# A change to a kernel

A Trainium2 kernel in Tile. Each change is traced through the code before it is run; then its result is given, and at the end why.

## The inputs

From the reference program:

~~~python
D_MODEL = 1024
BATCH = 1
SEQ = 1024
DEPTH = 2
CHUNK = 64
PAST_CHUNKS = 8
BAND = (PAST_CHUNKS + 1) * CHUNK
PAD = PAST_CHUNKS * CHUNK
N_LAYERS_A = DEPTH // 2
N_LAYERS_B = DEPTH - N_LAYERS_A
HEAD_DIM = 64
A_HEADS = D_MODEL // HEAD_DIM
A_WIDTH = A_HEADS * HEAD_DIM
MAX_REL = 128
B_HEADS = D_MODEL // (2 * HEAD_DIM)
B_WIDTH = B_HEADS * 2 * HEAD_DIM
ROT_DIM = HEAD_DIM // 4
ROPE_THETA = 500000.0
Q_BLOCK = 128
RMS_EPS = 1e-6
NEG_INF = -1e30
kernel_name = "yoco_chunked_relpos_diff_attention_trunk"
_drawn_inputs = setup_inputs
def setup_inputs(seed: int = 0) -> dict:
    key = jax.random.key(seed)
    ks = jax.random.split(key, 20)
    f32 = jnp.float32
    nrm = lambda k, shp, s: jax.random.normal(k, shp, f32) * s
    x = jax.random.normal(ks[0], (BATCH, SEQ, D_MODEL), f32)
    offset = jax.random.randint(ks[1], (BATCH, 1), 0, 64, dtype=jnp.int32) * CHUNK
    positions = (offset + jnp.arange(SEQ, dtype=jnp.int32)[None, :]).astype(jnp.int32)
    return {
        "x": x,
        "positions": positions,
        "a_norm_pre": 1.0 + nrm(ks[2], (N_LAYERS_A, D_MODEL), 0.01),
        "a_w_in": nrm(ks[3], (N_LAYERS_A, D_MODEL, 4 * A_WIDTH), D_MODEL ** -0.5),
        "a_rel_bias": nrm(ks[4], (N_LAYERS_A, A_HEADS, 2 * MAX_REL + 1), 0.5),
        "a_w_out": nrm(ks[5], (N_LAYERS_A, A_WIDTH, D_MODEL), A_WIDTH ** -0.5),
        "a_norm_post": 1.0 + nrm(ks[6], (N_LAYERS_A, D_MODEL), 0.01),
        "kv_norm": 1.0 + nrm(ks[7], (D_MODEL,), 0.01),
        "kv_w": nrm(ks[8], (D_MODEL, 2 * B_WIDTH), D_MODEL ** -0.5),
        "b_norm_pre": 1.0 + nrm(ks[9], (N_LAYERS_B, D_MODEL), 0.01),
        "b_w_in": nrm(ks[10], (N_LAYERS_B, D_MODEL, 2 * B_WIDTH), D_MODEL ** -0.5),
        "b_lambda_q1": nrm(ks[11], (N_LAYERS_B, HEAD_DIM), 0.1),
        "b_lambda_k1": nrm(ks[12], (N_LAYERS_B, HEAD_DIM), 0.1),
        "b_lambda_q2": nrm(ks[13], (N_LAYERS_B, HEAD_DIM), 0.1),
        "b_lambda_k2": nrm(ks[14], (N_LAYERS_B, HEAD_DIM), 0.1),
        "b_subln": 1.0 + nrm(ks[15], (N_LAYERS_B, 2 * HEAD_DIM), 0.01),
        "b_w_out": nrm(ks[16], (N_LAYERS_B, B_WIDTH, D_MODEL), B_WIDTH ** -0.5),
        "b_norm_post": 1.0 + nrm(ks[17], (N_LAYERS_B, D_MODEL), 0.01),
    }
def setup_inputs(seed=0):
    import zlib
    import numpy as np
    out = dict(_drawn_inputs(seed))
    spreads = {}
    factors = {'a_norm_pre': 3.009,
     'a_norm_post': 5.557,
     'kv_norm': 7.52,
     'b_norm_pre': 7.511,
     'b_subln': 8.0,
     'b_norm_post': 8.0}
    for name, (base, spread) in spreads.items():
        noise = np.random.default_rng([zlib.crc32(name.encode()), seed]).standard_normal(out[name].shape)
        drawn = base * np.exp(spread * noise) if base else spread * noise
        out[name] = __import__('jax').numpy.asarray(drawn.astype(out[name].dtype))
    for name, factor in factors.items():
        out[name] = (out[name] * factor).astype(out[name].dtype)
    return out
~~~

## The kernel

This version passes the check below.

~~~python
import heapq
import math
from collections import defaultdict
from contextlib import ExitStack
import concourse.bass as bass
import concourse.tile as tile
from concourse import mybir
from concourse.masks import make_identity
from concourse._compat import with_exitstack
F32 = mybir.dt.float32
F32R = mybir.dt.float32r
BF16 = mybir.dt.bfloat16
I32 = mybir.dt.int32
AF = mybir.ActivationFunctionType
ALU = mybir.AluOpType
AX = mybir.AxisListType
PSUM = bass.MemoryType.PSUM
DRAM = bass.MemoryType.DRAM
S = 1024
D = 1024
P = 128
NT = S // P
NC = D // P
AH = 16
NREL = 257
EPS = 1e-6
NEG = -1.0e30
BIG = 3.0e38
LAM_INIT = 0.8 - 0.6 * math.exp(-0.3 * 1)
INV2PI = 1.0 / (2.0 * math.pi)
RMAGIC = 12582912.0
def _split_two_pi(bits, n):
    out, rem = [], 2.0 * math.pi
    for k in range(n):
        e = math.floor(math.log2(abs(rem)))
        q = 2.0 ** (e - bits + 1)
        c = math.floor(rem / q) * q
        out.append(c)
        rem -= c
    out.append(rem)
    return out
TWO_PI_PARTS = _split_two_pi(11, 3)
def bcast_rows(ap, n):
    return ap.broadcast_to([P, n])
class Ticks:
    def __init__(self):
        self.pos = self.seq = 0
        self.pre = defaultdict(list)
        self.post = defaultdict(list)
        self.filler = None
    def at(self, t, fn):
        self.pre[max(t, self.pos)].append(fn)
    def after(self, t, fn):
        self._put(max(t, self.pos), fn, 1)
    def later(self, k, fn, rank=1):
        self._put(self.pos + k, fn, rank)
    def _put(self, t, fn, rank):
        self.seq += 1
        heapq.heappush(self.post[t], (rank, self.seq, fn))
    def tick(self, n):
        todo = self.pre[self.pos]
        while todo:
            todo.pop(0)()
        more = False
        if self.filler is not None:
            for _ in range(n):
                if next(self.filler, self) is self:
                    self.filler = None
                    break
            more = self.filler is not None
        todo = self.post[self.pos]
        while todo:
            heapq.heappop(todo)[2]()
        self.pos += 1
        return more
    def run(self, n, per):
        for _ in range(n):
            self.tick(per)
    def drain(self, per):
        while self.tick(per):
            pass
@with_exitstack
def trunk(ctx, tc, x, positions, a_norm_pre, a_w_in, a_rel_rev, a_w_out, a_norm_post,
          kv_norm, kv_w, b_norm_pre, b_w_in, lq1, lk1, lq2, lk2, b_subln, b_w_out,
          b_norm_post, rope_freq, rope_sign, out):
    nc = tc.nc
    V, A, G, T = nc.vector, nc.scalar, nc.gpsimd, nc.tensor
    dma = nc.sync.dma_start
    adma = nc.scalar.dma_start
    K = Ticks()
    x2 = x[0]
    o2 = out[0]
    w_in_a = a_w_in[0].rearrange("(c p) n -> p c n", p=P)
    w_out_a = a_w_out[0].rearrange("(c p) n -> p c n", p=P)
    w_kv = kv_w.rearrange("(c p) n -> p c n", p=P)
    w_in_b = b_w_in[0].rearrange("(c p) n -> p c n", p=P)
    w_out_b = b_w_out[0].rearrange("(c p) n -> p c n", p=P)
    rel = a_rel_rev[0]
    cp = ctx.enter_context(tc.tile_pool(name="const", bufs=1))
    mp = ctx.enter_context(tc.tile_pool(name="main", bufs=2))
    dp = ctx.enter_context(tc.tile_pool(name="scratch", bufs=1, space=DRAM))
    psS = ctx.enter_context(tc.tile_pool(name="psS", bufs=1, space=PSUM))
    psP = ctx.enter_context(tc.tile_pool(name="psP", bufs=3, space=PSUM))
    psT = ctx.enter_context(tc.tile_pool(name="psT", bufs=2, space=PSUM))
    psV = ctx.enter_context(tc.tile_pool(name="psV", bufs=1, space=PSUM))
    bias_t = [dp.tile([NT + 1, P, 640], F32, name=f"bias_t{h}") for h in range(AH)]
    rev = dp.tile([AH, 383], F32, name="rev")
    skew = [dp.tile([P * 383], F32, name=f"skew{h}") for h in range(AH)]
    otA = [dp.tile([D, 256], F32, name=f"otA{p}") for p in range(4)]
    otB = [dp.tile([D, 256], F32, name=f"otB{p}") for p in range(4)]
    hsc = [dp.tile([P, D], F32, name=f"hsc{t}") for t in range(NT)]
    trig = dp.tile([2, P, S], F32, name="trig")
    R1 = cp.tile([P, 16, 1024], F32R, name="R1")
    R2 = cp.tile([P, 16, 1024], F32R, name="R2")
    ident = cp.tile([P, P], F32, name="ident")
    mhalf = cp.tile([P, 1], F32, name="mhalf")
    mone = cp.tile([P, 1], F32, name="mone")
    halfpi = cp.tile([P, 1], F32, name="halfpi")
    def st():
        return mp.tile([P, 1], F32, tag="st", name="st", bufs=20)
    def acc_tile():
        return psP.tile([P, 512], F32, tag="pp", name="acc")
    def tp_tile():
        return psT.tile([P, 512], F32, tag="tp", name="tp")
    def av_tile():
        return psV.tile([P, 512], F32, tag="av", name="av")
    def inverse(a):
        r = st()
        G.tensor_tensor(out=r, in0=a, in1=mone, op=ALU.pow)
        return r
    def rstd_of(sums, n):
        r = st()
        if len(sums) == 2:
            G.tensor_scalar(out=r, in0=sums[0], scalar1=sums[1], scalar2=1.0 / n, op0=ALU.add, op1=ALU.mult)
            G.tensor_scalar(out=r, in0=r, scalar1=1.0, scalar2=EPS, op0=ALU.mult, op1=ALU.add)
        else:
            G.tensor_scalar(out=r, in0=sums[0], scalar1=1.0 / n, scalar2=EPS, op0=ALU.mult, op1=ALU.add)
        G.tensor_tensor(out=r, in0=r, in1=mhalf, op=ALU.pow)
        return r
    def sumsq(src, dump):
        ss = st()
        A.activation(dump, src, AF.Square, accum_out=ss)
        return ss
    def hi_of(src, hi):
        A.copy(out=hi, in_=src)
    def lo_of(src, hi, lo):
        V.tensor_tensor(out=lo, in0=src, in1=hi.bitcast(F32), op=ALU.subtract)
    def w_dma(view, cols):
        w = mp.tile([P, NC, P], F32, tag="wst", name="wst", bufs=2)
        ins = adma(out=w, in_=view[:, :, cols:cols + P])
        return w, ins
    def w_split(w, gain):
        hi = mp.tile([P, NC, P], F32R, tag="whi", name="whi", bufs=2)
        lo = mp.tile([P, NC, P], F32R, tag="wlo", name="wlo", bufs=2)
        if gain is None:
            G.tensor_scalar(out=hi, in0=w, scalar1=1.0, scalar2=1.0, op0=ALU.mult, op1=ALU.mult)
            K.later(1, lambda: lo_of(w, hi, lo), 2)
        else:
            G.tensor_tensor(out=w, in0=w, in1=gain.unsqueeze(2).broadcast_to([P, NC, P]), op=ALU.mult)
            K.later(2, lambda: hi_of(w, hi))
            K.later(3, lambda: lo_of(w, hi, lo), 2)
        return hi, lo
    class Weights:
        def __init__(self, specs):
            self.specs, self.raw, self.cut, self.loads = specs, {}, {}, []
        def load(self, k):
            if k < len(self.specs):
                self.raw[k], ins = w_dma(*self.specs[k][:2])
                self.loads.append(ins)
        def split(self, k):
            self.load(k + 1)
            self.cut[k] = w_split(self.raw[k], self.specs[k][2])
    def mm_group(w, xT):
        hi, lo = w
        acc = acc_tile()
        for c in range(NC):
            T.matmul(acc, lhsT=hi[:, c, :], rhs=xT(0, c), start=(c == 0), stop=False)
            yield acc
            T.matmul(acc, lhsT=hi[:, c, :], rhs=xT(1, c), start=False, stop=False)
            yield acc
            T.matmul(acc, lhsT=lo[:, c, :], rhs=xT(0, c), start=False, stop=(c == NC - 1))
            yield acc
    ORDER = ((0, 0), (1, 0), (0, 1), (1, 1), (2, 0), (3, 0), (2, 1), (3, 1))
    def proj_stream(W, xT, done):
        seq = [(u, kind, half) for u in range(8) for kind, half in ORDER]
        for n, (u, kind, half) in enumerate(seq):
            m = 0
            for acc in mm_group(W.cut[4 * u + kind], xT(half)):
                m += 1
                if m == 2 and n + 1 < len(seq):
                    k = 4 * seq[n + 1][0] + seq[n + 1][1]
                    if k not in W.cut:
                        W.split(k)
                if m == 24:
                    done(u, kind, half, acc)
                yield
    pcol = cp.tile([P, 8], I32, name="pcol")
    p0 = cp.tile([P, 1], I32, name="p0")
    dma(out=pcol, in_=positions.rearrange("o (p j) -> p (o j)", j=8))
    adma(out=p0, in_=positions[:, 0:1].broadcast_to([P, 1]))
    xts = {}
    def x_load(t):
        if t < 3:
            xts[t] = mp.tile([P, D], F32, tag="h", name="xt", bufs=3)
        elif t == 3:
            xts[t] = mp.tile([P, NC, P], F32, tag="wlo", name="xt", bufs=2).rearrange("p c n -> p (c n)")
        elif t < 7:
            xts[t] = lp.tile([P, D], F32, tag="s", name="xt", bufs=4)
        else:
            xts[t] = lp.tile([P, D], F32, tag="bb", name="xt", bufs=3)
        dma(out=xts[t], in_=x2[t * P:(t + 1) * P, :])
    x_load(0)
    gbc = mp.tile([P, D], F32, tag="gbc", name="gbc", bufs=1)
    dma(out=gbc, in_=a_norm_pre.broadcast_to([P, D]))
    for t in range(1, 4):
        x_load(t)
    WA = Weights([(w_in_a, kc * D + u * P, None) for u in range(8) for kc in (1, 0, 2, 3)])
    make_identity(nc, ident)
    ctx.enter_context(tc.manual_schedule())
    G.memset(mhalf, -0.5)
    G.memset(mone, -1.0)
    G.memset(halfpi, 0.5 * math.pi)
    xr = {}
    def x_rstd(t):
        return rstd_of([sumsq(xts[t], R2[:, 10 + t % 2, :])], D)
    frame = cp.tile([P, 8], I32, name="frame")
    G.iota(frame, pattern=[[1, 8]], base=0, channel_multiplier=8)
    ph = cp.tile([P, 8], I32, name="ph")
    pl = cp.tile([P, 8], I32, name="pl")
    p0h = cp.tile([P, 2], I32, name="p0h")
    dh = cp.tile([P, 8], F32, name="dh")
    dl = cp.tile([P, 8], F32, name="dl")
    p0f = cp.tile([P, 2], F32, name="p0f")
    fr = cp.tile([P, 8], F32, name="fr")
    dev = cp.tile([P, 1], F32, name="dev")
    V.tensor_scalar(out=ph, in0=pcol, scalar1=16, scalar2=None, op0=ALU.arith_shift_right)
    V.tensor_scalar(out=pl, in0=pcol, scalar1=65535, scalar2=None, op0=ALU.bitwise_and)
    V.tensor_scalar(out=p0h[:, 0:1], in0=p0, scalar1=16, scalar2=None, op0=ALU.arith_shift_right)
    V.tensor_scalar(out=p0h[:, 1:2], in0=p0, scalar1=65535, scalar2=None, op0=ALU.bitwise_and)
    V.tensor_copy(out=p0f, in_=p0h)
    V.tensor_copy(out=fr, in_=frame)
    V.tensor_copy(out=dh, in_=ph)
    V.tensor_copy(out=dl, in_=pl)
    V.tensor_scalar(out=dh, in0=dh, scalar1=p0f[:, 0:1], scalar2=65536.0, op0=ALU.subtract, op1=ALU.mult)
    V.scalar_tensor_tensor(out=dl, in0=dl, scalar=p0f[:, 1:2], in1=fr, op0=ALU.subtract, op1=ALU.subtract)
    V.tensor_tensor(out=dl, in0=dl, in1=dh, op=ALU.add)
    V.tensor_tensor(out=dl, in0=dl, in1=dl, op=ALU.mult)
    V.tensor_reduce(out=dev, in_=dl, axis=AX.X, op=ALU.max)
    fps = tp_tile()
    T.transpose(fps[0:1, 0:P], dev, ident)
    flf = cp.tile([1, 1], F32, name="flf")
    fli = cp.tile([1, 1], I32, name="fli")
    V.tensor_reduce(out=flf, in_=fps[0:1, 0:P], axis=AX.X, op=ALU.max)
    V.tensor_scalar(out=flf, in0=flf, scalar1=1.0, scalar2=None, op0=ALU.min)
    V.tensor_copy(out=fli, in_=flf)
    for t in range(2):
        xr[t] = x_rstd(t)
        if t == 0:
            WA.load(0)
    flag = nc.values_load(fli[0:1, 0:1], min_val=0, max_val=1)
    with tc.tile_pool(name="general", bufs=1) as gp, tc.If(flag > 0):
        general_bias(nc, tc, gp, positions, rel, bias_t)
    lp = ctx.enter_context(tc.tile_pool(name="late", bufs=2))
    lsum = cp.tile([P, 2], F32, name="lsum")
    nlam = cp.tile([P, 1], F32, name="nlam")
    sub = cp.tile([P, 1], F32, name="sub")
    kvg = cp.tile([P, NC], F32, name="kvg")
    bng = cp.tile([P, NC], F32, name="bng")
    fq = cp.tile([P, 1], F32, name="fq")
    sg = cp.tile([P, 1], F32, name="sg")
    cells = {}
    def small_loads():
        lt = lp.tile([P, 512], F32, tag="g", name="lt", bufs=4)
        cells["lv"] = lv = lt[:, 0:256].rearrange("p (k n) -> p k n", n=64)
        cells["lprod"] = lt[:, 256:384].rearrange("p (k n) -> p k n", n=64)
        for k, a in enumerate((lq1, lk1, lq2, lk2)):
            dma(out=lv[:, k, :], in_=a.broadcast_to([P, 64]))
        dma(out=sub, in_=b_subln.rearrange("o p -> p o"))
        dma(out=kvg, in_=kv_norm.rearrange("(c p) -> p c", p=P))
        dma(out=bng, in_=b_norm_pre[0].rearrange("(c p) -> p c", p=P))
        dma(out=fq, in_=rope_freq)
        dma(out=sg, in_=rope_sign)
    def small_work():
        lv, lprod = cells["lv"], cells["lprod"]
        V.tensor_tensor(out=lprod, in0=lv[:, 0::2, :], in1=lv[:, 1::2, :], op=ALU.mult)
        V.tensor_reduce(out=lsum, in_=lprod, axis=AX.X, op=ALU.add)
        A.activation(lsum, lsum, AF.Exp)
        V.tensor_scalar(out=nlam, in0=lsum[:, 1:2], scalar1=lsum[:, 0:1], scalar2=-LAM_INIT,
                        op0=ALU.subtract, op1=ALU.add)
        V.tensor_scalar(out=sub, in0=sub, scalar1=0.5 * (1.0 - LAM_INIT), scalar2=None, op0=ALU.mult)
    def bias_table():
        rr_t = lp.tile([P, S], F32, tag="bb", name="rr_t", bufs=3)
        tabr, rr = rr_t[0:AH, 0:NREL], rr_t[0:AH, 512:512 + 383]
        dma(out=tabr, in_=rel)
        def fill():
            V.tensor_scalar(out=rr[:, 0:127], in0=tabr[:, 0:1].broadcast_to([AH, 127]), scalar1=8.0, scalar2=None,
                            op0=ALU.mult)
            V.tensor_scalar(out=rr[:, 127:383], in0=tabr[:, 0:256], scalar1=8.0, scalar2=None, op0=ALU.mult)
            dma(out=rev, in_=rr)
        K.later(6, fill)
    def bias_skew(h):
        dma(out=skew[h].rearrange("(o p x) -> o p x", o=1, x=383),
            in_=rev[h:h + 1].unsqueeze(1).broadcast_to([1, P, 383]))
    def bias_build(h, k):
        def part1():
            b = mp.tile([P, D], F32, tag="h", name="b", bufs=3)
            dma(out=b[:, 384:640], in_=skew[h][127:127 + P * 382].rearrange("(p x) -> p x", x=382)[:, 0:256])
            K.later(4, lambda: part2(b))
        def part2(b):
            V.tensor_copy(out=b[:, 0:384], in_=b[:, 384:385].broadcast_to([P, 384]))
            V.memset(b[64:128, 0:64], NEG)
            V.memset(b[0:64, 576:640], NEG)
            dma(out=bias_t[h][NT], in_=b[:, 0:640])
        K.later(k, lambda: bias_skew(h))
        K.later(k + 4, part1)
    def uT_dst(R, t):
        half, k = t // 4, (t % 4) * P
        return lambda hl, cg: R[:, half * 8 + cg * 4:half * 8 + cg * 4 + 4, hl * 512 + k:hl * 512 + k + P]
    def uT(R):
        return lambda half: lambda hl, c: R[:, half * 8 + c, hl * 512:(hl + 1) * 512]
    def transposed(u, cg, dst):
        pt = tp_tile()
        for k in range(4):
            c = cg * 4 + k
            T.transpose(pt[:, k * P:(k + 1) * P], u[:, c * P:(c + 1) * P], ident)
        pv = pt.rearrange("p (c n) -> p c n", n=P)
        K.later(0, lambda: hi_of(pv, dst(0, cg)))
        K.later(1, lambda: lo_of(pv, dst(0, cg), dst(1, cg)))
    def norm_in(t, k):
        def b():
            xt = xts[t]
            r = x_rstd(t) if t not in xr else xr[t]
            K.later(1, lambda: V.scalar_tensor_tensor(out=xt, in0=xt, scalar=r, in1=gbc,
                                                      op0=ALU.mult, op1=ALU.mult), 0)
            for cg in range(2):
                K.at(K.pos + 2 + cg, lambda cg=cg: transposed(xt, cg, uT_dst(R1, t)))
        K.after(k, b)
    def slots_of(R):
        def qq(half, head):
            return R[:, half * 8 + head, :].rearrange("p (l n) -> p l n", l=2)
        def ks(par, half):
            return R[:, par * 8 + 2 + half, :].rearrange("p (h n) -> p h n", h=2)
        def vv(par, half):
            return R[:, par * 8 + 4 + half, :].rearrange("p (b n) -> p b n", b=4)
        def pt(k):
            return R[:, 14 + k % 2, :].rearrange("p (l n) -> p l n", l=2)
        return qq, ks, vv, pt
    qqA, ksA, vvA, ptA = slots_of(R2)
    qqB, ksB, vvB, ptB = slots_of(R1)
    ptc = [0]
    def halves(m):
        return slice(64 * m, 64 * m + 64), slice(64 - 64 * m, 128 - 64 * m)
    def split_q(src, qq, half, k):
        def lo():
            for m in range(2):
                r, o = halves(m)
                q = qq(half, m)
                lo_of(src[r, :], q[r, 0, :], q[r, 1, :])
                dma(out=q[o].bitcast(F32), in_=q[r].bitcast(F32))
        def hi():
            for m in range(2):
                r, o = halves(m)
                hi_of(src[r, :], qq(half, m)[r, 0, :])
        K.later(k, hi)
        K.later(k + 1, lo)
    def split_k(src, kt, k):
        def hi():
            for m in range(2):
                r, o = halves(m)
                hi_of(src[r, :], kt[r, m, :])
        def lo():
            for m in range(2):
                r, o = halves(m)
                lo_of(src[r, :], kt[r, m, :], kt[o, m, :])
        K.later(k, hi)
        K.later(k + 1, lo)
    def v_tokens(acc, view, hi, lo):
        vt = lp.tile([P, 512], F32, tag="px", name="vt", bufs=3)
        K.later(0, lambda: A.copy(out=vt, in_=acc))
        def tr():
            pt = tp_tile()
            for b in range(4):
                T.transpose(pt[:, b * P:(b + 1) * P], vt[:, b * P:(b + 1) * P], ident)
            pv = view(pt)
            K.later(0, lambda: hi_of(pv, hi))
            K.later(1, lambda: lo_of(pv, hi, lo))
        K.at(K.pos + 2, tr)
    def gate(acc, gl):
        th = lp.tile([P, 512], F32, tag="px", name="th", bufs=3)
        g = lp.tile([P, 512], F32, tag="g", name="g", bufs=4)
        gl.append(g)
        K.later(0, lambda: A.activation(th, acc, AF.Tanh, scale=0.5))
        K.later(1, lambda: V.scalar_tensor_tensor(out=g, in0=th, scalar=1.0, in1=acc, op0=ALU.add, op1=ALU.mult))
    def store(dst, u, ot):
        dma(out=dst[u * P:(u + 1) * P, :], in_=ot)
        stored[dst.name] += 1
    gA = defaultdict(list)
    gB = defaultdict(list)
    def doneA(u, kind, half, acc):
        par = u % 2
        if kind == 0:
            split_k(acc, ksA(par, half), 0)
        elif kind == 2:
            v = vvA(par, half).rearrange("p b (h l n) -> p b h l n", h=2, l=2)
            v_tokens(acc, lambda pt: pt.rearrange("p (b h n) -> p b h n", b=4, h=2),
                     v[:, :, :, 0, :], v[:, :, :, 1, :])
        elif kind == 1:
            split_q(acc, qqA, half, 0)
        else:
            gate(acc, gA[u])
    def qk(qq, ksf, head, i, j0):
        sp = psS.tile([P, 1024], F32, tag="sp", name="sp")
        q = qq(i // 4, head)
        lo_c, hi_c = j0 * P, (i + 1) * P
        for kh in range(2):
            a, b = max(lo_c, kh * 512), min(hi_c, kh * 512 + 512)
            if a >= b:
                continue
            for l in range(2):
                T.matmul(sp[:, a:b], lhsT=q[:, l, (i % 4) * P:(i % 4 + 1) * P],
                         rhs=ksf(kh)[:, head, a - kh * 512:b - kh * 512],
                         start=(l == 0), stop=(l == 1))
        return sp[:, lo_c:hi_c]
    def scores(sp, add, w):
        s = lp.tile([P, 1024], F32, tag="s", name="s", bufs=4)
        mx = st()
        V.tensor_tensor_reduce(out=s[:, 0:w], in0=sp, in1=add, op0=ALU.add,
                               op1=ALU.min, scale=-0.125, scalar=BIG, accum_out=mx)
        return s, mx
    def expo(s, mx, w):
        sums = st()
        A.activation(s[:, 0:w], s[:, 0:w], AF.Exp, bias=mx, scale=-1.0, accum_out=sums)
        return sums
    def attA(u, base):
        par = u % 2
        for sidx in range(8):
            pr, hh = sidx // 2, sidx % 2
            attA_pair(u, par, pr, hh, base + 6 * sidx)
    avs = {}
    def attA_pair(u, par, pr, hh, t0):
        i0, i1 = 2 * pr, 2 * pr + 1
        sm = {}
        def head(i, t):
            j0 = max(0, i - 4)
            w = (i + 1 - j0) * P
            cell = {}
            def load():
                bt = lp.tile([P, 1024], F32, tag="bb", name="bt", bufs=3)
                dma(out=bt[:, 640 - w:640],
                    in_=bias_t[2 * u + hh][bass.ds(flag * (i - NT) + NT, 1)]
                    .rearrange("o p c -> (o p) c")[:, 640 - w:640])
                cell["b"] = bt
            def mm():
                cell["sp"] = qk(qqA, lambda kh: ksA(par, kh), hh, i, j0)
            def red():
                cell["s"], cell["mx"] = scores(cell["sp"], cell["b"][:, 640 - w:640], w)
                sm[i] = (cell["s"], j0)
            def ex():
                sums = expo(cell["s"], cell["mx"], w)
                r = inverse(sums)
                s = cell["s"]
                G.tensor_scalar(out=s[:, 0:w], in0=s[:, 0:w], scalar1=r, scalar2=0.5,
                                op0=ALU.mult, op1=ALU.mult)
            K.after(t - 6, load)
            K.at(t, mm)
            K.after(t, red)
            K.after(t + 1, ex)
        head(i0, t0)
        head(i1, t0 + 3)
        a0, a1 = max(0, i0 - 4), max(0, i1 - 4)
        units = [(j, (i0, i1)) for j in range(a1, i0 + 1)]
        if a0 < a1:
            units.append((a0, (i0,)))
        units.append((i1, (i1,)))
        groups, cur = [], []
        for un in units:
            if sum(len(z[1]) for z in cur) + len(un[1]) > 4:
                groups.append(cur)
                cur = []
            cur.append(un)
        groups.append(cur)
        def batch(b, grp, t):
            def tr():
                tp = tp_tile()
                col = 0
                for j, iis in grp:
                    for i in iis:
                        s, j0 = sm[i]
                        T.transpose(tp[:, col:col + P], s[:, (j - j0) * P:(j - j0 + 1) * P], ident)
                        col += P
                pt = ptA(ptc[0])
                ptc[0] += 1
                K.later(0, lambda: hi_of(tp[:, 0:col], pt[:, 0, 0:col]))
                K.later(1, lambda: lo_of(tp[:, 0:col], pt[:, 0, 0:col], pt[:, 1, 0:col]), 0)
                K.at(K.pos + 3, lambda: av(pt))
            def av(pt):
                if b == 0 and hh == 0:
                    avs[0] = av_tile()
                acc = avs[0]
                col = 0
                for n_, (j, iis) in enumerate(grp):
                    n = P * len(iis)
                    o0 = hh * 256 + (0 if iis[0] == i0 else P)
                    first = b == 0 and n_ == 0
                    last = b == len(groups) - 1 and n_ == len(grp) - 1
                    for l in range(2):
                        T.matmul(acc[:, o0:o0 + n], lhsT=vvA(par, j // 4)[:, j % 4, hh * P:(hh + 1) * P],
                                 rhs=pt[:, l, col:col + n], start=(first and l == 0),
                                 stop=(last and l == 1))
                    col += n
                if last and hh == 1:
                    combine(acc)
            K.at(t, tr)
        def combine(acc):
            tt = lp.tile([P, 256], F32, tag="o", name="tt", bufs=4)
            ot = lp.tile([P, 256], F32, tag="o", name="ot", bufs=4)
            g = gA[u][pr // 2][:, (pr % 2) * 256:(pr % 2 + 1) * 256]
            def c1():
                A.copy(out=tt[0:64, :], in_=acc[64:128, 0:256])
                A.copy(out=tt[64:128, :], in_=acc[0:64, 256:512])
            def c2():
                V.tensor_tensor(out=ot[0:64, :], in0=acc[0:64, 0:256], in1=tt[0:64, :], op=ALU.add)
                V.tensor_tensor(out=ot[64:128, :], in0=acc[64:128, 256:512], in1=tt[64:128, :], op=ALU.add)
            def c3():
                G.tensor_tensor(out=ot, in0=ot, in1=g, op=ALU.mult)
                K.later(1, lambda: store(otA[pr], u, ot))
            K.later(0, c1)
            K.later(1, c2)
            K.later(2, c3)
        for b, grp in enumerate(groups):
            batch(b, grp, t0 + (7, 8, 10)[b])
    def wout(view, R, n, k):
        def chunks(c):
            cs = slice(n * 512, (n + 1) * 512)
            w = mp.tile([P, 2, 512], F32, tag="h", name="w", bufs=3)
            adma(out=w, in_=view[:, c:c + 2, cs])
            hi = R[:, n * 8 + c:n * 8 + c + 2, 0:512]
            lo = R[:, n * 8 + c:n * 8 + c + 2, 512:1024]
            K.later(4, lambda: G.tensor_scalar(out=hi, in0=w, scalar1=1.0, scalar2=1.0,
                                               op0=ALU.mult, op1=ALU.mult))
            K.later(5, lambda: lo_of(w, hi, lo), 2)
        for c in range(0, NC, 2):
            K.after(k + c, lambda c=c: chunks(c))
    stored = defaultdict(int)
    class OutTiles:
        def __init__(self, src):
            self.src, self.raw, self.cut = src, {}, {}
        def load(self, t):
            if t < NT:
                src = self.src[t // 2]
                assert stored[src.name] == 8
                o = mp.tile([P, NC, P], F32, tag="wst", name="oT", bufs=2)
                dma(out=o, in_=src.rearrange("(c p) n -> p c n", p=P)[:, :, (t % 2) * P:(t % 2 + 1) * P])
                self.raw[t] = o
        def split(self, t):
            o = self.raw[t]
            hi = mp.tile([P, NC, P], F32R, tag="whi", name="ohi", bufs=2)
            lo = mp.tile([P, NC, P], F32R, tag="wlo", name="olo", bufs=2)
            G.tensor_scalar(out=hi, in0=o, scalar1=1.0, scalar2=1.0, op0=ALU.mult, op1=ALU.mult)
            K.later(1, lambda: lo_of(o, hi, lo), 0)
            self.cut[t] = (hi, lo)
    OUT = [(0, 0), (1, 0), (0, 1), (1, 1)] + [(t, n) for t in range(2, NT) for n in range(2)]
    def out_stream(O, R, gpost, res, dst, more):
        ys, fin = {}, {}
        for gi, (t, n) in enumerate(OUT):
            hi, lo = O.cut[t]
            y = acc_tile()
            ys[t, n] = y
            m = 0
            for c in range(NC):
                for lhs, l in ((hi, 0), (hi, 1), (lo, 0)):
                    T.matmul(y, lhsT=lhs[:, c, :], rhs=R[:, n * 8 + c, l * 512:(l + 1) * 512],
                             start=(m == 0), stop=(m == 23))
                    m += 1
                    if m == 2:
                        if gi + 1 < len(OUT) and OUT[gi + 1][0] not in O.cut:
                            O.split(OUT[gi + 1][0])
                        if n == 1:
                            h = mp.tile([P, D], F32, tag="h", name="hres", bufs=3)
                            dma(out=h, in_=res(t))
                            fin[t] = h
                    if m == 4 and gi + 2 < len(OUT) and OUT[gi + 2][0] not in O.raw:
                        O.load(OUT[gi + 2][0])
                    if m == 24:
                        if n == 0:
                            ys[t, 0] = early(t, y)
                        else:
                            finish(t, ys[t, 0], y, fin[t], gpost, dst(t), more)
                    yield
    def early(t, y):
        dump = lp.tile([P, 512], F32, tag="px", name="ye", bufs=3)
        ss = sumsq(y, dump)
        if t >= 2:
            return y, ss
        A.copy(out=dump, in_=y)
        return dump, ss
    def finish(t, first, y1, h, gpost, dst, more):
        y0, s0 = first
        z = mp.tile([P, D], F32, tag="h", name="z", bufs=3)
        r = rstd_of([s0, sumsq(y1, z[:, 512:1024])], D)
        def b():
            for k, y in enumerate((y0, y1)):
                cs = slice(k * 512, (k + 1) * 512)
                V.scalar_tensor_tensor(out=z[:, cs], in0=y, scalar=r, in1=gpost[0][:, cs],
                                       op0=ALU.mult, op1=ALU.mult)
        def c():
            V.tensor_tensor(out=h, in0=h, in1=z, op=ALU.add)
            dma(out=dst, in_=h)
            if more is not None:
                more(t, h, z)
        K.later(1, b, 0)
        K.later(2, c, 0)
    def trig_tables(half, step):
        cs = slice(half * 512, (half + 1) * 512)
        ang, n, na = (lp.tile([P, 512], F32, tag=tag, name=tag, bufs=1) for tag in ("sw0", "sw1", "mask"))
        dma(out=ang.bitcast(I32), in_=positions[:, cs].broadcast_to([P, 512]))
        def ts(o, i, s1, s2, op0, op1=None):
            return lambda: V.tensor_scalar(out=o, in0=i, scalar1=s1, scalar2=s2, op0=op0,
                                           **({} if op1 is None else {"op1": op1}))
        def madd(m, c):
            return lambda: V.scalar_tensor_tensor(out=ang, in0=m, scalar=-c, in1=ang, op0=ALU.mult, op1=ALU.add)
        todo = [lambda: V.tensor_copy(out=ang, in_=ang.bitcast(I32)), ts(ang, ang, fq, None, ALU.mult)]
        for rnd in range(2):
            todo.append(ts(n, ang, INV2PI, RMAGIC, ALU.mult, ALU.add))
            todo.append(ts(n, n, -RMAGIC, None, ALU.add))
            if rnd == 0:
                todo.append(ts(na, n, 1.0 / 512.0, RMAGIC, ALU.mult, ALU.add))
                todo.append(ts(na, na, -RMAGIC, 512.0, ALU.add, ALU.mult))
                todo.append(lambda: V.tensor_tensor(out=n, in0=n, in1=na, op=ALU.subtract))
            for c in TWO_PI_PARTS:
                if rnd == 0:
                    todo.append(madd(na, c))
                todo.append(madd(n, c))
        todo.append(ts(ang, ang, math.pi, -math.pi, ALU.min, ALU.max))
        todo.append(ts(n, ang, -1.0, None, ALU.mult))
        todo.append(lambda: V.tensor_tensor(out=n, in0=n, in1=ang, op=ALU.min))
        todo.append(lambda: A.activation(n, n, AF.Sin, bias=halfpi, scale=1.0))
        todo.append(lambda: A.activation(ang, ang, AF.Sin))
        todo.append(lambda: dma(out=trig[0, :, cs], in_=n))
        todo.append(ts(ang, ang, sg, None, ALU.mult))
        todo.append(lambda: dma(out=trig[1, :, cs], in_=ang))
        for k, f in enumerate(todo):
            K.later(3 + step * k, f, 2)
    rot = {}
    def layer_b_tiles():
        for k, nm in enumerate(("cos", "sin")):
            rot[nm] = lp.tile([P, S], F32, tag="bb", name=nm, bufs=3)
            dma(out=rot[nm], in_=trig[k])
        rot["mask"] = mask = lp.tile([P, S], BF16, tag="mask", name="mask", bufs=1)
        G.memset(mask, 0.0)
        G.memset(mask[0:64, S - 64:S], NEG)
        for k in range(2):
            rot[k] = lp.tile([P, 512], F32, tag=f"sw{k}", name=f"sw{k}", bufs=1)
            G.memset(rot[k], 0.0)
    swc = [0]
    def rope(acc, half, then):
        cs = slice(half * 512, (half + 1) * 512)
        xs = lp.tile([P, 512], F32, tag="px", name="xs", bufs=3)
        w = rot[swc[0] % 2]
        swc[0] += 1
        def a():
            A.copy(out=xs, in_=acc)
            for m in (0, 64):
                dma(out=w[m:m + 8, :], in_=xs[m + 8:m + 16, :])
                dma(out=w[m + 8:m + 16, :], in_=xs[m:m + 8, :])
        K.later(0, a)
        K.later(2, lambda: G.tensor_tensor(out=xs, in0=xs, in1=rot["cos"][:, cs], op=ALU.mult))
        K.later(3, lambda: G.tensor_tensor(out=w, in0=w, in1=rot["sin"][:, cs], op=ALU.mult))
        K.later(6, lambda: V.tensor_tensor(out=xs, in0=xs, in1=w, op=ALU.add))
        then(xs, 7)
    def doneB(u, kind, half, acc):
        par = u % 2
        if kind == 0:
            rope(acc, half, lambda xs, k: split_k(xs, ksB(par, half), k))
        elif kind == 2:
            v = vvB(par, half).rearrange("p b (l n) -> p b l n", l=2)
            v_tokens(acc, lambda pt: pt.rearrange("p (b n) -> p b n", b=4), v[:, :, 0, :], v[:, :, 1, :])
        elif kind == 1:
            rope(acc, half, lambda xs, k: split_q(xs, qqB, half, k))
        else:
            gate(acc, gB[u])
    def attB(u, base):
        par = u % 2
        for i in range(NT):
            attB_block(u, par, i, base + 6 * i)
    def attB_block(u, par, i, t0):
        w = (i + 1) * P
        cell = {}
        def part(m, t):
            def mm():
                cell["sp"] = qk(qqB, lambda kh: ksB(par, kh), m, i, 0)
            def red():
                cell[m] = scores(cell["sp"], rot["mask"][:, S - w:S], w)
            def ex():
                cell[m, "sum"] = expo(*cell[m], w)
            K.at(t, mm)
            K.after(t, red)
            K.after(t + 1, ex)
        def norm():
            cell["r0"] = inverse(cell[0, "sum"])
            r1 = inverse(cell[1, "sum"])
            cell["nc"] = st()
            G.tensor_scalar(out=cell["nc"], in0=cell[0, "sum"], scalar1=r1, scalar2=nlam,
                            op0=ALU.mult, op1=ALU.mult)
        def mix():
            s0, s1 = cell[0][0], cell[1][0]
            V.scalar_tensor_tensor(out=s0[:, 0:w], in0=s1[:, 0:w], scalar=cell["nc"], in1=s0[:, 0:w],
                                   op0=ALU.mult, op1=ALU.add)
        part(0, t0)
        part(1, t0 + 3)
        K.after(t0 + 5, norm)
        K.after(t0 + 6, mix)
        nbat = (i + 4) // 4
        def batch(b, t):
            j0 = 4 * b
            nb = min(4, i + 1 - j0)
            def tr():
                tp = tp_tile()
                s0 = cell[0][0]
                for k in range(nb):
                    T.transpose(tp[:, k * P:(k + 1) * P], s0[:, (j0 + k) * P:(j0 + k + 1) * P], ident)
                pt = ptB(ptc[0])
                ptc[0] += 1
                K.later(0, lambda: hi_of(tp[:, 0:nb * P], pt[:, 0, 0:nb * P]))
                K.later(1, lambda: lo_of(tp[:, 0:nb * P], pt[:, 0, 0:nb * P], pt[:, 1, 0:nb * P]), 0)
                K.at(K.pos + 3, lambda: av(pt))
            def av(pt):
                if b == 0:
                    if i % 2 == 0:
                        avs[0] = av_tile()
                acc = avs[0][:, (i % 2) * 256:(i % 2) * 256 + 256]
                for k in range(nb):
                    for l in range(2):
                        T.matmul(acc, lhsT=pt[:, l, k * P:(k + 1) * P], rhs=vvB(par, b)[:, k, :],
                                 start=(j0 + k == 0 and l == 0), stop=(j0 + k == i and l == 1))
                if b == nbat - 1:
                    close(acc)
            K.at(t, tr)
        def close(acc):
            tt = lp.tile([P, 256], F32, tag="o", name="tt", bufs=4)
            r0 = cell["r0"]
            def c2():
                V.scalar_tensor_tensor(out=tt[:, 0:P], in0=acc[:, 0:P], scalar=r0, in1=tt[:, 0:P],
                                       op0=ALU.mult, op1=ALU.add)
            def c3():
                cell["r"] = rstd_of([sumsq(tt[:, 0:P], tt[:, P:256])], P)
            def c4():
                V.tensor_scalar(out=tt[:, P:256], in0=tt[:, 0:P], scalar1=cell["r"], scalar2=None, op0=ALU.mult)
            def c5():
                if i % 2 == 0:
                    avs["o"] = acc_tile()
                T.transpose(avs["o"][:, (i % 2) * P:(i % 2 + 1) * P], tt[:, P:256], ident)
                if i % 2 == 1:
                    K.later(0, c6)
            def c6():
                pr = i // 2
                ot = lp.tile([P, 256], F32, tag="o", name="ot", bufs=4)
                V.scalar_tensor_tensor(out=ot, in0=avs["o"][:, 0:256], scalar=sub,
                                       in1=gB[u][pr // 2][:, (pr % 2) * 256:(pr % 2 + 1) * 256],
                                       op0=ALU.mult, op1=ALU.mult)
                store(otB[pr], u, ot)
            K.later(0, lambda: A.activation(tt[:, 0:P], acc[:, P:256], AF.Copy, scale=r0))
            K.later(1, c2)
            K.later(2, c3)
            K.later(4, c4)
            K.at(K.pos + 6, c5)
        for b in range(nbat):
            batch(b, t0 + 8 + b)
    gpost = {}
    def load_gpost(src):
        g = mp.tile([P, D], F32, tag="gbc", name="gbc", bufs=1)
        dma(out=g, in_=src.broadcast_to([P, D]))
        gpost[0] = g
    def next_norm(t, h, z):
        def a():
            r = rstd_of([sumsq(h, z)], D)
            K.later(1, lambda: A.activation(z, h, AF.Copy, scale=r))
        K.later(1, a)
        for cg in range(2):
            K.at(K.pos + 4 + 2 * cg, lambda cg=cg: transposed(z, cg, uT_dst(R2, t)))
    WB = Weights([(w, off + u * P, gn) for u in range(8)
                  for w, off, gn in ((w_kv, 0, kvg), (w_in_b, 0, bng), (w_kv, D, kvg), (w_in_b, D, bng))])
    OA, OB = OutTiles(otA), OutTiles(otB)
    def tile_of(ap):
        return lambda t: ap[t * P:(t + 1) * P, :]
    FILL = 4
    START = 7
    IDLE_A, IDLE_B = 2, 8
    out_a = START + 384 + IDLE_A
    start_b = out_a + 96
    out_b = start_b + 384 + IDLE_B
    def program():
        yield from proj_stream(WA, uT(R1), doneA)
        for _ in range(FILL * IDLE_A):
            yield
        yield from out_stream(OA, R1, gpost, tile_of(x2), lambda t: hsc[t], next_norm)
        yield from proj_stream(WB, uT(R2), doneB)
        for _ in range(FILL * IDLE_B):
            yield
        yield from out_stream(OB, R2, gpost, lambda t: hsc[t], tile_of(o2), None)
    K.after(3, lambda: WA.split(0))
    bias_table()
    for t in range(4, 8):
        x_load(t)
    for t in range(4):
        norm_in(t, t)
    for t in range(4, 8):
        norm_in(t, START + 3 * (t - 4) - 1)
    for h in range(AH):
        K.after(START + (1 if h < 2 else 48 * (h // 2) + 8 * (h % 2) - 12), lambda h=h: bias_build(h, 0))
    for u in range(8):
        attA(u, START + 48 * u + 24)
        attB(u, start_b + 48 * u + 24)
    K.after(START + 14, small_loads)
    K.after(START + 28, small_work)
    for half in range(2):
        K.after(START + 60 + 80 * half, lambda half=half: trig_tables(half, 2))
    K.after(START + 40, lambda: load_gpost(a_norm_post))
    K.after(start_b + 40, lambda: load_gpost(b_norm_post))
    K.after(start_b - 8, lambda: WB.load(0))
    K.after(start_b - 6, layer_b_tiles)
    K.after(start_b - 5, lambda: WB.split(0))
    for O, w, R, t0, lead in ((OA, w_out_a, R1, out_a, 6), (OB, w_out_b, R2, out_b, 7)):
        idle = IDLE_A if O is OA else IDLE_B
        wout(w, R, 0, t0 - idle - 15)
        wout(w, R, 1, t0 - idle - 3)
        K.after(t0 - lead, lambda O=O: O.load(0))
        K.after(t0 - lead + 1, lambda O=O: O.load(1))
        K.after(t0 - 3, lambda O=O: O.split(0))
    K.run(START, 0)
    K.filler = program()
    K.drain(FILL)
    K.run(20, 0)
def general_bias(nc, tc, gp, positions, rel, bias_t):
    V = nc.vector
    dma = nc.sync.dma_start
    kk = gp.tile([P, S], I32, name="kk")
    k2 = gp.tile([P, S], I32, name="k2")
    kh = gp.tile([P, S], F32, name="kh")
    kl = gp.tile([P, S], F32, name="kl")
    qi = gp.tile([P, 24], I32, name="qi")
    pq = gp.tile([P, 16], F32, name="pq")
    idx = gp.tile([P, 640], F32, name="idx")
    msk = gp.tile([P, 640], F32, name="msk")
    acc = gp.tile([P, 4, 640], F32, name="acc")
    tab = gp.tile([P, 4, NREL], F32, name="tab")
    cnt = gp.tile([P, 1], F32, name="cnt")
    dma(out=kk, in_=positions.broadcast_to([P, S]))
    V.tensor_scalar(out=k2, in0=kk, scalar1=16, scalar2=None, op0=ALU.arith_shift_right)
    V.tensor_copy(out=kh, in_=k2)
    V.tensor_scalar(out=k2, in0=kk, scalar1=65535, scalar2=None, op0=ALU.bitwise_and)
    V.tensor_copy(out=kl, in_=k2)
    dma(out=qi[:, 0:8], in_=positions.rearrange("o (i p) -> p (o i)", p=P))
    V.tensor_scalar(out=qi[:, 8:16], in0=qi[:, 0:8], scalar1=16, scalar2=None, op0=ALU.arith_shift_right)
    V.tensor_scalar(out=qi[:, 16:24], in0=qi[:, 0:8], scalar1=65535, scalar2=None, op0=ALU.bitwise_and)
    V.tensor_copy(out=pq, in_=qi[:, 8:24])
    for hg in range(0, AH, 4):
        dma(out=tab, in_=rel[hg:hg + 4, :].unsqueeze(0).broadcast_to([P, 4, NREL]))
        for i in range(NT):
            n = min(i + 1, 5) * P
            k0, c0 = (i + 1) * P - n, 640 - n
            ix, mk = idx[:, c0:640], msk[:, c0:640]
            V.tensor_scalar(out=ix, in0=kh[:, k0:k0 + n], scalar1=pq[:, i:i + 1], scalar2=65536.0,
                            op0=ALU.subtract, op1=ALU.mult)
            V.scalar_tensor_tensor(out=ix, in0=kl[:, k0:k0 + n], scalar=pq[:, 8 + i:9 + i], in1=ix,
                                   op0=ALU.subtract, op1=ALU.add)
            V.tensor_scalar(out=ix, in0=ix, scalar1=128.0, scalar2=-128.0, op0=ALU.min, op1=ALU.max)
            V.tensor_scalar(out=ix, in0=ix, scalar1=128.0, scalar2=None, op0=ALU.add)
            V.memset(acc[:, :, c0:640], 0.0)
            V.memset(cnt, 0.0)
            with tc.For_i(0, NREL, 1) as t:
                V.tensor_scalar(out=mk, in0=ix, scalar1=cnt, scalar2=8.0, op0=ALU.is_equal, op1=ALU.mult)
                V.tensor_scalar(out=cnt, in0=cnt, scalar1=1.0, scalar2=None, op0=ALU.add)
                for h in range(4):
                    V.scalar_tensor_tensor(out=acc[:, h, c0:640], in0=mk, scalar=tab[:, h, bass.ds(t, 1)],
                                           in1=acc[:, h, c0:640], op0=ALU.mult, op1=ALU.add)
            for h in range(4):
                if i >= 4:
                    V.memset(acc[64:128, h, 0:64], NEG)
                V.memset(acc[0:64, h, 576:640], NEG)
                dma(out=bias_t[hg + h][i, :, c0:640], in_=acc[:, h, c0:640])
_INS = ["x", "positions", "a_norm_pre", "a_w_in", "a_rel_bias", "a_w_out", "a_norm_post",
        "kv_norm", "kv_w", "b_norm_pre", "b_w_in", "b_lambda_q1", "b_lambda_k1",
        "b_lambda_q2", "b_lambda_k2", "b_subln", "b_w_out", "b_norm_post"]
def _rope_constants():
    import numpy as np
    half = 8
    inv = np.power(np.float32(500000.0), -np.arange(half, dtype=np.float32) * np.float32(2.0) / np.float32(16)).astype(np.float32)
    f = np.zeros((P, 1), np.float32)
    s = np.zeros((P, 1), np.float32)
    for m in (0, 64):
        f[m:m + 8, 0] = inv
        f[m + 8:m + 16, 0] = inv
        s[m:m + 8, 0] = -1.0
        s[m + 8:m + 16, 0] = 1.0
    return f, s
def kernel(**inputs):
    import numpy as np
    import concourse.bacc as bacc
    from concourse.bass_utils import run_bass_kernel_spmd
    nc = bacc.Bacc("TRN2", target_bir_lowering=False, num_devices=1, dynamic_dma_scratch_size=1024)
    arrays, args = {}, []
    def add(name, a):
        a = np.ascontiguousarray(a)
        arrays[f"in_{name}_dram"] = a
        args.append(nc.dram_tensor(f"in_{name}_dram", a.shape, mybir.dt.from_np(a.dtype), kind="ExternalInput").ap())
    for name in _INS:
        a = np.asarray(inputs[name])
        if name == "a_rel_bias":
            a = a[:, :, ::-1]
        add(name, a)
    freq, sign = _rope_constants()
    add("rope_freq", freq)
    add("rope_sign", sign)
    args.append(nc.dram_tensor("out_0_dram", (1, S, D), F32, kind="ExternalOutput").ap())
    with tile.TileContext(nc) as tc:
        trunk(tc, *args)
    r = run_bass_kernel_spmd(nc, [arrays], core_ids=[0])
    return r.results[0]["out_0_dram"]
~~~

## The check

Each version is built for the chip and then run in the instruction-level simulator with its race detector on. The run must end, and the outputs must be finite and agree with the reference within bounds. A version can fail by a data race, a semaphore race, a deadlock, NaN or inf, wrong values, a read of memory that it has not written, or a refusal by the build. The simulator fills memory that was never written with NaN and refuses most reads of bytes that still belong to an earlier tile. Tile gives a tile its slot at its first write; tiles of one tag take their slots in the order in which the code first writes them, while other ready work may be reordered; a deadlock over slots is found when the kernel is built.

## Change 1, to the kernel above

~~~diff
--- before.py
+++ after.py
@@ -88,6 +88,7 @@
     dma = nc.sync.dma_start
     adma = nc.scalar.dma_start
     K = Ticks()
+    START = 7
     x2 = x[0]
     o2 = out[0]
     w_in_a = a_w_in[0].rearrange("(c p) n -> p c n", p=P)
@@ -297,7 +298,7 @@
                             op0=ALU.mult)
             V.tensor_scalar(out=rr[:, 127:383], in0=tabr[:, 0:256], scalar1=8.0, scalar2=None, op0=ALU.mult)
             dma(out=rev, in_=rr)
-        K.later(6, fill)
+        K.later(START, fill)
     def bias_skew(h):
         dma(out=skew[h].rearrange("(o p x) -> o p x", o=1, x=383),
             in_=rev[h:h + 1].unsqueeze(1).broadcast_to([1, P, 383]))
@@ -318,8 +319,8 @@
         return lambda hl, cg: R[:, half * 8 + cg * 4:half * 8 + cg * 4 + 4, hl * 512 + k:hl * 512 + k + P]
     def uT(R):
         return lambda half: lambda hl, c: R[:, half * 8 + c, hl * 512:(hl + 1) * 512]
-    def transposed(u, cg, dst):
-        pt = tp_tile()
+    def transposed(u, cg, dst, spare=False):
+        pt = acc_tile() if spare else tp_tile()
         for k in range(4):
             c = cg * 4 + k
             T.transpose(pt[:, k * P:(k + 1) * P], u[:, c * P:(c + 1) * P], ident)
@@ -333,7 +334,7 @@
             K.later(1, lambda: V.scalar_tensor_tensor(out=xt, in0=xt, scalar=r, in1=gbc,
                                                       op0=ALU.mult, op1=ALU.mult), 0)
             for cg in range(2):
-                K.at(K.pos + 2 + cg, lambda cg=cg: transposed(xt, cg, uT_dst(R1, t)))
+                K.at(K.pos + 2 + t // 4 + cg, lambda cg=cg: transposed(xt, cg, uT_dst(R1, t), t < 4 and cg))
         K.after(k, b)
     def slots_of(R):
         def qq(half, head):
@@ -784,7 +785,6 @@
     def tile_of(ap):
         return lambda t: ap[t * P:(t + 1) * P, :]
     FILL = 4
-    START = 7
     IDLE_A, IDLE_B = 2, 8
     out_a = START + 384 + IDLE_A
     start_b = out_a + 96
~~~

### Trace

1. The diff, hunk by hunk.
- `START = 7` moves to the top of `trunk`; its value is unchanged.
- `fill` goes from `K.later(6, ...)` to `K.later(START, ...)`. It touches `rr_t` (tag "bb") and DRAM `rev`.
- `transposed` gains `spare`, which takes `acc_tile()` (psP, tag "pp", 3 bufs) instead of `tp_tile()` (psT, 2 bufs).
- `norm_in` adds `t // 4` to the tick of both transposes, and passes `t < 4 and cg` as `spare`. It touches R1, xt and PSUM.
- The old `START` line goes away.

2. Is `START` defined before each use? It is assigned beside `K = Ticks()`, ahead of every closure and of `out_a`. With the same value, every derived tick stays put. Closed by `START = 7`.

3. Does `rev` still get written before it is read? `bias_table()` runs at pos 0, so `fill` lands in post[7]. The first readers come from `K.after(START + 1, ...)`, which is post[8], where `K.later(k, lambda: bias_skew(h))` with k=0 pushes into the same post[8]. Write at 7, read at 8. The "bb" tag: rr_t, then xt 7, then the `bt` loads, the first at tick 31-6=25. `fill` is long past by then. Closed.

4. Do the borrowed "pp" tiles collide with projection? For t=0..3, b runs in post[t]. The cg=1 transposes run at pre[3], pre[4], pre[5], pre[6], using slots 0, 1, 2, 0. Their reads are hi in post[t+3] and lo in post[t+4]. Slot 0 is reused at pre[6] after its last read in post[4]. The first `mm_group` acc at tick 7 takes slot 1, last read in post[5]. The group at tick 13 takes slot 2, last read in post[6], and the one at tick 19 takes slot 0, last read in post[7]. No cycle arises. The tile is [P, 512] F32, one whole bank, and its transposes write fp32. The group's first matmul carries `start=(c == 0)`; the Trainium skill's PSUM page says such a matmul clears the bank's bits, so bits left by the transposes do not add in. Closed.

5. Are the half-0 columns of R1 ready? For t=3, cg=0: transpose pre[5], hi post[5], lo post[6], ahead of the tick-7 matmuls. For cg=1: transpose pre[6], hi post[6], lo post[7]; chunk c=4 is first read at matmul 13, tick 10. Closed.

6. Are the half-1 columns ready? `norm_in(t, START + 3 * (t - 4) - 1)` gives k = 6, 9, 12, 15 for t=4..7. With `K.pos + 2 + t // 4 + cg`, the transposes are:
- t=4: pre[9], pre[10]
- t=5: pre[12], pre[13]
- t=6: pre[15], pre[16]
- t=7: pre[18], pre[19]

For t=7, cg=0, `K.later(0, hi_of)` lands in post[18] and `K.later(1, lo_of)` in post[19].

7. When does the stream first read half 1? `K.run(START, 0)` covers ticks 0 to 6. From tick 7, four `next` calls per tick issue one matmul each. A group is 24 matmuls, so six ticks: (0,0) in 7-12, (1,0) in 13-18, (0,1) in 19-24. In `tick`, the filler runs before `post`. Tick 19 therefore issues matmuls 1 to 4 of the half-1 group before post[19].
- Matmul 1: `rhs=xT(0, 0)`, R1[:, 8, 0:512]. The t=7 columns 384:512 were written in post[18]. Good.
- Matmul 2: `rhs=xT(1, 0)`, R1[:, 8, 512:1024]. The t=7 columns 896:1024 are written by `lo_of` only in post[19], after this read in code order.

8. Could anything else have filled R1[:, 8, 896:1024]? The sum-of-squares dumps go to `R2[:, 10 + t % 2, :]`. `slots_of(R1)` and `wout` into R1 act hundreds of ticks later. R1 is a const-pool tile with one slot. No earlier writer exists. Could the write be waited for? Dependencies follow the traced order, so the later `lo_of` is ordered behind the matmul as write-after-read; it is no race. The removed tick was exactly the margin: at k+2 the lo part fell in post[18].

9. The remaining places. Matmul 5 (`xT(1, 1)`) is in tick 20, after post[19]. For cg=1 of t=7, hi is post[19] and lo post[20], before chunk 4 at tick 22. xt 7 is last read at pre[19], before "bb" reuse at tick 25; xt 4-6 (tag "s") are free before the first score tile at tick 31. These hold.

10. Weighing. The one fault is certain on every schedule: matmul 2 of the first half-1 K group reads 128 columns of R1 that nothing has written. Those bytes hold the fill NaN, which would spread into 128 tokens of K if the run went on. The root and first event is the never-written read, so G is forecast, with NaN on the way (E) as the nearest alternative description.

Verdict before the run: it reads memory that it has not written, or goes out of bounds (chance of passing: 3 in 100).

### Result

The version read memory that it had not written, or went out of bounds.

~~~text
RuntimeError: Attempt to read data for sbuf tensor R1_125 (id: 6) accessed memory that's partially uninitialized
~~~

## Trying a fix

Step 7 found this fault: the `R1_125` that the message calls partially uninitialized is R1, whose columns 896:1024 of chunk row 8 matmul 2 reads in tick 19. The repair can bring the t=7 `lo_of` to post[18] or earlier, with the matmuls kept on their ticks; starting `norm_in` one tick earlier keeps the added wait.

~~~diff
--- before.py
+++ after.py
@@ -806,5 +806,5 @@
         norm_in(t, t)
     for t in range(4, 8):
-        norm_in(t, START + 3 * (t - 4) - 1)
+        norm_in(t, START + 3 * (t - 4) - 2)
     for h in range(AH):
         K.after(START + (1 if h < 2 else 48 * (h // 2) + 8 * (h % 2) - 12), lambda h=h: bias_build(h, 0))
~~~

For t=4..7 the norms start at ticks 5, 8, 11 and 14. The t=7 transposes fall at pre[17] and pre[18], so the first low parts land in post[18] and the second in post[19], before ticks 19 and 22 read them. The inputs are already loaded in code order, and no tile is added. The borrowed banks keep the order found safe in step 4. What remains is a second fault that the first one hid, which looks unlikely. Chance of passing: 92 in 100.

The patched version passed the check.

The run confirms that starting the four norms one tick earlier cures the never-written read; the patched version was not run on a chip. The added tick between scaling and transposing stays, but the t=4..7 transposes return to the ticks they had before the change, so any later placement is given up. The t=7, cg=0 low part falls in post[18], the last post before its first read, so it has no tick to spare. The moved `fill` and the "pp" tiles passed together with this patch.

## Why change 1 failed

The rule is that of `tick`: the filler runs before `post`, so a low part that is put in a `post` must be traced by the post of the tick before the filler first reads it. Before the change, `K.pos + 2 + cg` gave exactly that, with the t=7 low part in post[18]. A chip would be harmed too: dependencies follow traced order, so the late write waits behind the matmul, which multiplies leftover SBUF bytes into K for the last 128 tokens (not run).

The trace in hindsight. The forecast was right. Step 7 decided it, by setting the filler's tick-19 matmuls against post[19], and step 8 excluded an earlier writer and a race. The message names R1 but not the columns; that they are 896:1024 of chunk row 8 follows from the tick count in steps 6 to 8, and the pass after the earlier start agrees with it. The result also shows that neither the moved `fill` nor the borrowed "pp" tiles failed first. The patched version keeps both of those edits and the extra `t // 4`, so it shows them sound under the simulator with the earlier start. No second fault was named.

To carry over. When a change shifts a producer in a hand-ticked schedule, recompute the tick of its last write, here the lo part of the last tile, and compare it with the consumer's first read, including which of the two runs first inside one tick.
